# A change to a kernel

A Trainium2 kernel in Tile. Each change is traced through the code before it is run; then its result is given, and at the end why.

## The inputs

From the reference program:

~~~python
D_MODEL = 1024
BATCH = 1
SEQ = 1024
DEPTH = 2
CHUNK = 64
N_MIXERS = 3
ALPHA = (2.0 * DEPTH) ** 0.25
BETA = (8.0 * DEPTH) ** -0.25
LN_EPS = 1e-5
RMS_EPS = 1e-6
SC_WIDTH = 3
MLA_HEADS = 8
QK_NOPE = 128
QK_ROPE = 64
V_HEAD = 128
Q_LORA = 3 * D_MODEL // 8
KV_LORA = D_MODEL // 4
ROPE_THETA = 10000.0
Q_BLOCK = 128
CONF_WIDTH = 31
D_FF = 4 * D_MODEL
N_A = len(range(0, DEPTH, N_MIXERS))
N_B = len(range(1, DEPTH, N_MIXERS))
N_C = len(range(2, DEPTH, N_MIXERS))
kernel_name = "hybrid_chunk_causal_deepnorm_trunk"
_drawn_inputs = setup_inputs
def setup_inputs(seed: int = 0) -> dict:
    key = jax.random.key(seed)
    ks = iter(jax.random.split(key, 40))
    D = D_MODEL
    gain = lambda shape: 1.0 + 0.02 * jax.random.normal(next(ks), shape, jnp.float32)
    bias = lambda shape: 0.02 * jax.random.normal(next(ks), shape, jnp.float32)
    return {
        "x": jax.random.normal(next(ks), (BATCH, SEQ, D), jnp.float32),
        "sc_w_in": _normal(next(ks), (N_A, D, 3 * D), D),
        "sc_conv_w": _normal(next(ks), (N_A, SC_WIDTH, D), SC_WIDTH),
        "sc_w_out": _normal(next(ks), (N_A, D, D), D, BETA),
        "mla_w_dq": _normal(next(ks), (N_B, D, Q_LORA), D),
        "mla_g_q": gain((N_B, Q_LORA)),
        "mla_w_uq": _normal(next(ks), (N_B, Q_LORA, MLA_HEADS * (QK_NOPE + QK_ROPE)), Q_LORA),
        "mla_w_dkv": _normal(next(ks), (N_B, D, KV_LORA + QK_ROPE), D),
        "mla_g_kv": gain((N_B, KV_LORA)),
        "mla_w_uk": _normal(next(ks), (N_B, KV_LORA, MLA_HEADS, QK_NOPE), KV_LORA),
        "mla_w_uv": _normal(next(ks), (N_B, KV_LORA, MLA_HEADS, V_HEAD), KV_LORA, BETA),
        "mla_w_o": _normal(next(ks), (N_B, MLA_HEADS * V_HEAD, D), MLA_HEADS * V_HEAD, BETA),
        "cf_w_pw1": _normal(next(ks), (N_C, D, 2 * D), D),
        "cf_b_pw1": bias((N_C, 2 * D)),
        "cf_dw_w": _normal(next(ks), (N_C, CONF_WIDTH, D), CONF_WIDTH),
        "cf_dw_b": bias((N_C, D)),
        "cf_norm_g": gain((N_C, D)),
        "cf_norm_b": bias((N_C, D)),
        "cf_w_pw2": _normal(next(ks), (N_C, D, D), D, BETA),
        "cf_b_pw2": bias((N_C, D)),
        "ff_w1": _normal(next(ks), (DEPTH, D, D_FF), D, BETA),
        "ff_w2": _normal(next(ks), (DEPTH, D_FF, D), D_FF, BETA),
        "ln_mix_g": gain((DEPTH, D)),
        "ln_mix_b": bias((DEPTH, D)),
        "ln_ff_g": gain((DEPTH, D)),
        "ln_ff_b": bias((DEPTH, D)),
    }
def setup_inputs(seed=0):
    import zlib
    import numpy as np
    out = dict(_drawn_inputs(seed))
    spreads = {}
    factors = {'mla_w_dq': 3.478,
     'mla_g_q': 8.0,
     'mla_w_uq': 3.49,
     'mla_w_dkv': 2.8,
     'mla_g_kv': 8.0,
     'mla_w_uk': 3.812}
    for name, (base, spread) in spreads.items():
        noise = np.random.default_rng([zlib.crc32(name.encode()), seed]).standard_normal(out[name].shape)
        drawn = base * np.exp(spread * noise) if base else spread * noise
        out[name] = __import__('jax').numpy.asarray(drawn.astype(out[name].dtype))
    for name, factor in factors.items():
        out[name] = (out[name] * factor).astype(out[name].dtype)
    return out
~~~

## The kernel

This version passes the check below.

~~~python
import concourse.bass as bass
import concourse.tile as tile
from concourse import mybir
from concourse.masks import make_identity
from concourse._compat import with_exitstack
F32 = mybir.dt.float32
F32R = mybir.dt.float32r
AF = mybir.ActivationFunctionType
ALU = mybir.AluOpType
AX = mybir.AxisListType
P = 128
T = 1024
D = 1024
NT = T // P
NK = D // P
HB = 512
HEADS = 8
DEPTH = 2
ALPHA = (2.0 * DEPTH) ** 0.25
LN_EPS = 1e-5
RMS_EPS = 1e-6
Q_LORA = 384
KV_LORA = 256
DFF = 4096
NF = DFF // P
SCALE = (128 + 64) ** -0.5
NEG = -3.0e38
GV_LN = 0
GV_CONV = 48
GV_GQ = 72
GV_GKV = 75
GV_N = 77
@with_exitstack
def trunk_kernel(ctx, tc, x, xT, w_sci, w_sco, w_lat, w_qk, w_rv, w_o, w_f1, w_f2, gvec, grow, rope, out):
    nc = tc.nc
    sb = ctx.enter_context(tc.tile_pool(name="sb", bufs=1))
    banks = []
    nb = [8]
    def psum(name):
        return tc.tile_pool(name=name, bufs=1, space=bass.MemoryType.PSUM, reuse_waits="tile")
    dr = ctx.enter_context(tc.tile_pool(name="dr", bufs=1, space=bass.MemoryType.DRAM))
    work = []
    def stage_pool(name):
        pool = tc.tile_pool(name=name, bufs=1, reuse_waits="tile")
        work.append(pool.__enter__())
        return pool
    NACT = 34
    def act1(dtype=F32R):
        return sb.tile([P, 2 * HB], dtype, tag="act", bufs=NACT, name="act")
    def act():
        t = act1()
        return t[:, 0:HB], t[:, HB:2 * HB]
    def tmp(w=T):
        return work[-1].tile([P, w], F32, tag="tmp", bufs=4, name="tmp")
    def row(w=HB):
        return sb.tile([P, w], F32, tag="row", bufs=4, name="row")
    def stat(w=8):
        return sb.tile([P, w], F32, tag="stat", bufs=6, name="stat")
    def xrt():
        return act1(F32)
    def psA():
        return banks[-1].tile([P, T], F32, tag="pA", bufs=2, name="pA")
    def psB():
        return banks[-1].tile([P, HB], F32, tag="pB", bufs=nb[0], name="pB")
    def split(src, hi, lo):
        nc.scalar.copy(hi, src)
        nc.vector.tensor_tensor(lo, src, hi.bitcast(F32), op=ALU.subtract)
    def wpair():
        t = work[-1].tile([P, 2 * T], F32R, tag="w", bufs=5, name="w")
        return t[:, 0:T], t[:, T:2 * T]
    def hbt():
        return work[-1].tile([P, HB], F32, tag="half", bufs=14, name="half")
    def fpair():
        t = work[-1].tile([P, 2 * HB], F32R, tag="fp", bufs=8, name="fp")
        return t[:, 0:HB], t[:, HB:2 * HB]
    def piece(src, w=T):
        wh, wl = wpair()
        for a in range(0, w, HB):
            b = min(w, a + HB)
            raw = work[-1].tile([P, HB], F32, tag="raw", bufs=2, name="raw")
            nc.sync.dma_start(raw[:, 0:b - a], src[:, a:b])
            split(raw[:, 0:b - a], wh[:, a:b], wl[:, a:b])
        return wh, wl
    def mm3(ps, lhs, rhs, first, last):
        (lh, ll), (rh, rl) = lhs, rhs
        nc.tensor.matmul(ps, lh, rh, start=first, stop=False)
        nc.tensor.matmul(ps, lh, rl, start=False, stop=False)
        nc.tensor.matmul(ps, ll, rh, start=False, stop=last)
    def cols(pr, a, b):
        return pr[0][:, a:b], pr[1][:, a:b]
    ident = sb.tile([P, P], F32, name="ident")
    make_identity(nc, ident)
    ones = sb.tile([P, 1], F32, name="ones")
    nc.vector.memset(ones, 1.0)
    gv = sb.tile([P, GV_N], F32, name="gv")
    nc.gpsimd.dma_start(gv, gvec)
    eps = sb.tile([P, 1], F32, name="eps")
    nc.vector.memset(eps, LN_EPS)
    warm = stat()
    nc.scalar.activation(warm[:, 0:1], eps, AF.Sqrt)
    def proj(ps, wp, k0, nk, rhs):
        for k in range(nk):
            mm3(ps, cols(wp, k0 + k * P, k0 + (k + 1) * P), rhs[k], k == 0, k == nk - 1)
    def token_out(t, lhs, wps, xr, first):
        n = len(lhs)
        c = slice((t % 4) * P, (t % 4 + 1) * P)
        for d in range(2):
            s = slice(d * HB, (d + 1) * HB)
            ps = psB()
            for i in range(n):
                lh, ll = lhs[i]
                mm3(ps, (lh[:, c], ll[:, c]), cols(wps[i], d * HB, (d + 1) * HB), i == 0, i == n - 1)
            if first:
                nc.vector.scalar_tensor_tensor(xr[:, s], xr[:, s], ALPHA, ps, op0=ALU.mult, op1=ALU.add)
            else:
                nc.vector.tensor_tensor(xr[:, s], xr[:, s], ps, op=ALU.add)
    def newton(r, v, t):
        nc.vector.tensor_tensor(t, r, r, op=ALU.mult)
        nc.vector.tensor_tensor(t, t, v, op=ALU.mult)
        nc.vector.tensor_scalar(t, t, -0.5, 1.5, op0=ALU.mult, op1=ALU.add)
        nc.vector.tensor_tensor(r, r, t, op=ALU.mult)
    def ln_stats(xr):
        s = stat(24)
        st = s[:, 0:12].rearrange("p (a b) -> p a b", a=2)
        for d in range(2):
            nc.vector.bn_stats(st[:, d], xr[:, d * HB:(d + 1) * HB])
        mv = s[:, 12:14]
        nc.vector.bn_aggr(mv, st)
        var, r, t = mv[:, 1:2], s[:, 14:15], s[:, 15:16]
        nc.scalar.activation(t, var, AF.Sqrt, bias=eps)
        nc.vector.reciprocal(r, t)
        nc.vector.tensor_scalar(t, var, LN_EPS, r, op0=ALU.add, op1=ALU.mult)
        nc.vector.tensor_scalar(t, t, r, -0.5, op0=ALU.mult, op1=ALU.mult)
        nc.vector.tensor_scalar(r, t, 1.5, r, op0=ALU.add, op1=ALU.mult)
        return mv[:, 0:1], r, s
    def ln_z(xr):
        mu, r, _ = ln_stats(xr)
        nc.vector.tensor_scalar(xr, xr, mu, r, op0=ALU.subtract, op1=ALU.mult)
    def ln_T(l, half, k, xrs, y, cut):
        ps = psB()
        for j in range(4):
            nc.tensor.transpose(ps[:, j * P:(j + 1) * P], xrs[half * 4 + j][:, k * P:(k + 1) * P], ident)
        nc.scalar.activation(y, ps, AF.Identity, scale=gv[:, l * 16 + k:l * 16 + k + 1],
                             bias=gv[:, l * 16 + 8 + k:l * 16 + 9 + k])
        if not cut:
            return None
        h, lo = act()
        split(y, h, lo)
        return h, lo
    def ln_rows(l):
        gr = []
        for i in range(2):
            for d in range(2):
                r = row()
                nc.gpsimd.dma_start(r, grow[2 * l + i:2 * l + i + 1, d * HB:(d + 1) * HB].broadcast_to([P, HB]))
                gr.append(r)
        return gr
    def ln_affine(xr, gr, engs):
        for d in range(2):
            s = slice(d * HB, (d + 1) * HB)
            engs[d].tensor_tensor(xr[:, s], xr[:, s], gr[d], op=ALU.mult)
            engs[d].tensor_tensor(xr[:, s], xr[:, s], gr[2 + d], op=ALU.add)
    class Stage:
        def __init__(self, keep):
            self.xt = [[None] * NK, [None] * NK]
            self.keep = keep
            self.y = [None] * NK
            self.todo = []
        def pump(self, n):
            for _ in range(min(n, len(self.todo))):
                self.todo.pop(0)()
        def add_T(self, l, half, xrs, order=range(NK)):
            def mk(k):
                def f():
                    if self.keep:
                        if self.y[k] is None:
                            self.y[k] = act1(F32)
                        y = self.y[k][:, half * HB:(half + 1) * HB]
                    else:
                        y = act1(F32)[:, 0:HB]
                    self.xt[half][k] = ln_T(l, half, k, xrs, y, not (self.keep and half and k < 4))
                return f
            self.todo += [mk(k) for k in order]
    def last_chunk(l, lhs_of, wps, xrs, first, zs):
        st = Stage(True)
        for t in range(NT):
            token_out(t, lhs_of(t), wps, xrs[t], first)
            ln_z(xrs[t])
            nc.gpsimd.dma_start(zs[t * P:(t + 1) * P], xrs[t])
            if t == 3:
                st.add_T(l, 0, xrs)
            if t > 3:
                st.pump(4)
        st.add_T(l, 1, xrs, (4, 5, 6, 7, 0, 1, 2, 3))
        return st
    NPAIR = NF // 2
    LEAD = 4
    def ffn(l, lnl, st, zs, hs, out_l, finish):
        xc = {1: st.xt[0][0:4], 2: st.xt[0][4:8]}
        raw = {}
        s1w = {}
        held = {}
        def load(p):
            raw[p] = [act1(F32), act1(F32)]
            for i in range(2):
                nc.sync.dma_start(raw[p][i], w_f1[l, p + NPAIR * i])
        def sums(p):
            (a11, a12), (a21, a22) = [(r[:, 0:HB], r[:, HB:T]) for r in raw[p]]
            s1 = s1w[p] = hbt()
            nc.gpsimd.tensor_tensor(s1, a21, a22, op=ALU.add)
            nc.gpsimd.tensor_tensor(a21, a11, a21, op=ALU.subtract)
            nc.gpsimd.tensor_tensor(a11, s1, a11, op=ALU.subtract)
            nc.gpsimd.tensor_tensor(a12, a12, a11, op=ALU.subtract)
        def operand(p, k):
            r1, r2 = raw[p]
            src = {1: r1[:, 0:HB], 2: r1[:, HB:T], 3: r1[:, HB:T], 4: r2[:, HB:T], 5: s1w.get(p),
                   6: r1[:, 0:HB], 7: r2[:, 0:HB]}[k]
            wh, wl = fpair()
            split(src, wh, wl)
            return wh, wl
        def product(p, k):
            wp = operand(p, k)
            ps = psB()
            for j in range(4):
                mm3(ps, cols(wp, j * P, (j + 1) * P), xc[k][j], j == 0, j == 3)
            return ps
        def add(o, a, b, op=ALU.add):
            nc.vector.tensor_tensor(o, a, b, op=op)
        def begin(p):
            s1 = hbt()
            nc.scalar.copy(s1, product(p, 1))
            c11 = hbt()
            add(c11, s1, product(p, 2))
            held[p] = [s1, c11, None]
        def rest(p):
            s1, c11, c12 = held.pop(p)
            ps = product(p, 6)
            if c12 is None:
                u2 = hbt()
                add(u2, s1, ps)
                u3 = hbt()
                add(u3, u2, product(p, 7))
                ps = product(p, 5)
                add(u2, u2, ps)
                c22 = hbt()
                add(c22, u3, ps)
                add(u2, u2, product(p, 3))
                c12 = u2
            else:
                add(c12, c12, ps)
                u3 = s1
                add(u3, s1, ps)
                add(u3, u3, product(p, 7))
                ps = product(p, 5)
                add(c12, c12, ps)
                c22 = hbt()
                add(c22, u3, ps)
            c21 = u3
            add(c21, u3, product(p, 4), ALU.subtract)
            a11, a21, a12, a22 = c11, c12, c21, c22
            for a in (a11, a21, a22, a12):
                nc.scalar.activation(a, a, AF.Relu)
                nc.scalar.activation(a, a, AF.Square)
            s1 = hbt()
            add(s1, a21, a22)
            s2 = hbt()
            add(s2, s1, a11, ALU.subtract)
            s3 = a21
            add(s3, a11, a21, ALU.subtract)
            s4 = hbt()
            add(s4, a12, s2, ALU.subtract)
            for k, a in ((1, a11), (4, a22), (5, s1), (6, s2), (7, s3), (2, a12), (3, s4)):
                nc.gpsimd.dma_start(hs[k, p], a)
        def combine(j):
            b11, b12 = st.y[j][:, 0:HB], st.y[j][:, HB:T]
            b21, b22 = st.y[j + 4][:, 0:HB], st.y[j + 4][:, HB:T]
            for k, o, a, b in ((5, b11, b12, b11), (7, b12, b22, b12), (6, b22, b22, b11), (4, b21, b22, b21)):
                (nc.gpsimd if k == 7 else nc.vector).tensor_tensor(o, a, b, op=ALU.subtract)
                h, lo = act()
                split(o, h, lo)
                xc.setdefault(k, []).append((h, lo))
        for p in range(LEAD):
            load(p)
        for p in range(LEAD):
            begin(p)
            st.pump(2)
            sums(p)
        st.pump(len(st.todo))
        xc[3] = st.xt[1][4:8]
        for p in range(LEAD):
            held[p][2] = hbt()
            add(held[p][2], held[p][0], product(p, 3))
            combine(p)
        for p in range(LEAD):
            rest(p)
            raw.pop(p)
        for p in range(LEAD, NPAIR):
            load(p)
            begin(p)
            sums(p)
            rest(p)
            raw.pop(p)
        gr = ln_rows(lnl)
        xrs = []
        for t in range(NT):
            xr = xrt()
            nc.sync.dma_start(xr, zs[t * P:(t + 1) * P])
            ln_affine(xr, gr, (nc.gpsimd, nc.gpsimd))
            xrs.append(xr)
        ta = [act1(F32) for _ in range(NPAIR // 2)]
        tb = [act1(F32) for _ in range(NPAIR // 2)]
        st2 = Stage(False)
        def second(k, p):
            sl = slice((p % 2) * HB, (p % 2 + 1) * HB)
            a, b = ta[p // 2][:, sl], tb[p // 2][:, sl]
            r, c = {1: (0, 0), 2: (1, 0), 5: (0, 1), 6: (1, 1), 3: (1, 1), 7: (0, 1), 4: (1, 0)}[k]
            w = a if k == 1 else b if k == 3 else hbt()
            nc.sync.dma_start(w, w_f2[l, p + NPAIR * r, :, c * HB:(c + 1) * HB])
            if k == 5:
                nc.gpsimd.tensor_tensor(a, w, a, op=ALU.subtract)
                w = a
            elif k == 6:
                nc.gpsimd.tensor_tensor(a, w, a, op=ALU.subtract)
                w = a
            elif k == 7:
                nc.gpsimd.tensor_tensor(b, b, w, op=ALU.subtract)
                w = b
            elif k == 4:
                nc.gpsimd.tensor_tensor(a, a, w, op=ALU.subtract)
                w = a
            wp = fpair()
            split(w, *wp)
            return wp
        parts = {1: ((0, 0), (0, 1), (1, 0), (1, 1)), 2: ((0, 0),), 5: ((0, 1), (1, 1)),
                 6: ((0, 1), (1, 0), (1, 1)), 3: ((0, 1),), 7: ((1, 0), (1, 1)), 4: ((1, 0),)}
        for k in (1, 2, 5, 6, 3, 7, 4):
            pss = [psB() for _ in range(4)]
            for p in range(NPAIR):
                hr = hbt()
                nc.sync.dma_start(hr, hs[k, p])
                hh, hl = act()
                split(hr, hh, hl)
                wp = second(k, p)
                for j in range(4):
                    c = slice(j * P, (j + 1) * P)
                    mm3(pss[j], (hh[:, c], hl[:, c]), wp, p == 0, p == NPAIR - 1)
                if k in (7, 4) and p >= 3:
                    st2.pump(1)
            for j in range(4):
                for i, d in parts[k]:
                    o = xrs[4 * i + j][:, d * HB:(d + 1) * HB]
                    if k == 1:
                        nc.vector.scalar_tensor_tensor(o, o, ALPHA, pss[j], op0=ALU.mult, op1=ALU.add)
                    else:
                        nc.vector.tensor_tensor(o, o, pss[j], op=ALU.subtract if k == 4 else ALU.add)
                if k in (3, 4):
                    finish(4 * (k == 4) + j, xrs)
            if k in (3, 4) and out_l is not None:
                st2.add_T(out_l, int(k == 4), xrs)
        return st2, xrs
    scope = psum("p0")
    banks.append(scope.__enter__())
    stage = stage_pool("s0")
    zs = [dr.tile([T, D], F32, name="z%d" % i) for i in range(2)]
    hs = {(k, p): dr.tile([P, HB], F32, name="h%d_%d" % (k, p)) for k in range(1, 8) for p in range(NPAIR)}
    xt0 = [[None] * NK, [None] * NK]
    xraw = []
    def load_xt(half, k):
        if half == 0:
            xraw.append(act1(F32))
        r = xraw[k][:, half * HB:(half + 1) * HB]
        nc.scalar.dma_start(r, xT[k * P:(k + 1) * P, half * HB:(half + 1) * HB])
    def split_xt(half, k):
        r = xraw[k][:, half * HB:(half + 1) * HB]
        h, lo = act()
        split(r, h, lo)
        xt0[half][k] = (h, lo)
    def gate(c, half, psc, psh, psb, carry):
        cy = tmp()
        ct, y = cy[:, 0:HB], cy[:, HB:T]
        nc.scalar.copy(ct, psc)
        u = row(HB + 2)
        if half == 0:
            nc.vector.memset(u[:, 0:2], 0.0)
        else:
            nc.vector.tensor_copy(u[:, 0:2], carry[:, HB:HB + 2])
        nc.vector.tensor_tensor(u[:, 2:HB + 2], ct, psh, op=ALU.mult)
        w = lambda i: gv[:, GV_CONV + 8 * i + c:GV_CONV + 8 * i + c + 1]
        nc.vector.tensor_scalar(y, u[:, 0:HB], w(0), None, op0=ALU.mult)
        nc.vector.scalar_tensor_tensor(y, u[:, 1:HB + 1], w(1), y, op0=ALU.mult, op1=ALU.add)
        nc.vector.scalar_tensor_tensor(y, u[:, 2:HB + 2], w(2), y, op0=ALU.mult, op1=ALU.add)
        nc.vector.tensor_tensor(y, y, psb, op=ALU.mult)
        h, lo = act()
        split(y, h, lo)
        return (h, lo), u
    yt = {}
    wraw = [act1(F32) for _ in range(3)]
    wps = [wpair() for _ in range(3)]
    for q in range(4):
        sl = slice(q * 256, (q + 1) * 256)
        load_xt(0, 2 * q)
        for i, m in enumerate((8, 16, 0)):
            nc.sync.dma_start(wraw[i][:, sl], w_sci[m][:, sl])
        load_xt(0, 2 * q + 1)
        split_xt(0, 2 * q)
        for i in range(3):
            split(wraw[i][:, sl], wps[i][0][:, sl], wps[i][1][:, sl])
        split_xt(0, 2 * q + 1)
    for k in range(NK):
        load_xt(1, k)
    for k in range(NK):
        split_xt(1, k)
    carry = None
    for half in range(2):
        pss = [psB() for _ in range(3)]
        for k in range(NK):
            for i in range(3):
                mm3(pss[i], cols(wps[i], k * P, (k + 1) * P), xt0[half][k], k == 0, k == NK - 1)
        yt[0, half], carry = gate(0, half, *pss, carry)
    xrs = [xrt() for _ in range(NT)]
    for t in range(NT):
        nc.vector.tensor_copy(xrs[t][:, 0:1], carry[:, 0:1])
        nc.gpsimd.dma_start(xrs[t], x[t * P:(t + 1) * P])
    def sc_channel(c):
        wp = [piece(w_sci[m]) for m in (8 + c, 16 + c, c)]
        carry = None
        for half in range(2):
            pss = [psB() for _ in range(3)]
            for i in range(3):
                proj(pss[i], wp[i], 0, NK, xt0[half])
            yt[c, half], carry = gate(c, half, *pss, carry)
    for c in range(1, 5):
        sc_channel(c)
    wso = [piece(w_sco[i]) for i in range(4)]
    for t in range(NT):
        token_out(t, [yt[i, t // 4] for i in range(4)], wso, xrs[t], True)
    for c in range(5, 8):
        sc_channel(c)
    wso = [piece(w_sco[4 + i]) for i in range(4)]
    st = last_chunk(0, lambda t: [yt[4 + i, t // 4] for i in range(4)], wso, xrs, False, zs[0])
    stage.__exit__(None, None, None)
    stage = stage_pool("s1")
    spill = dr.tile([T, D], F32, name="spill")
    def keep_z(t, xrs):
        ln_z(xrs[t])
        nc.gpsimd.dma_start(spill[t * P:(t + 1) * P], xrs[t])
    st, xrs = ffn(0, 0, st, zs[0], hs, 1, keep_z)
    stage.__exit__(None, None, None)
    stage = stage_pool("s2")
    XT = st.xt
    lat = {}
    acc = {}
    def latent(i, half, wp):
        ps = psB()
        proj(ps, wp, 0, NK, XT[half])
        if i == 5:
            return ps
        hs = slice(half * HB, (half + 1) * HB)
        if half == 0:
            lat[i] = act1(F32)
            if i in (0, 3):
                acc[i // 3] = act1(F32)
        lat[i, half] = lat[i][:, hs]
        nc.scalar.copy(lat[i, half], ps)
        a = acc[i // 3][:, hs]
        if i in (0, 3):
            nc.scalar.activation(a, ps, AF.Square)
        else:
            sq = tmp(HB)
            nc.scalar.activation(sq, ps, AF.Square)
            nc.vector.tensor_tensor(a, a, sq, op=ALU.add)
    def rms_rstd(g, half, n):
        ps = psB()
        for j in range(4):
            c = half * HB + j * P
            nc.tensor.matmul(ps[:, j:j + 1], acc[g][:, c:c + P], ones, start=True, stop=True)
        s = stat(24)
        v, r, t = s[:, 0:4], s[:, 4:8], s[:, 8:12]
        nc.vector.tensor_scalar(v, ps[:, 0:4], 1.0 / n, RMS_EPS, op0=ALU.mult, op1=ALU.add)
        nc.scalar.activation(t, v, AF.Sqrt)
        nc.vector.reciprocal(r, t)
        newton(r, v, t)
        return r
    def rms_scale(rs, half, ids, gcol):
        r = psB()
        for j in range(4):
            nc.tensor.matmul(r[:, j * P:(j + 1) * P], rs[:, j:j + 1].broadcast_to([P, P]), ident,
                             start=True, stop=True)
        o = []
        for j, i in enumerate(ids):
            y = tmp(HB)
            nc.vector.scalar_tensor_tensor(y, lat[i, half], gv[:, gcol + j:gcol + j + 1], r,
                                           op0=ALU.mult, op1=ALU.mult)
            h, lo = act()
            split(y, h, lo)
            o.append((h, lo))
        return o
    lw = [piece(w_lat[i]) for i in range(3)]
    for i in range(3):
        latent(i, 0, lw[i])
        st.pump(4)
    for i in range(3):
        latent(i, 1, lw[i])
    ropes = []
    for i in range(2):
        for half in range(2):
            r = row()
            nc.gpsimd.dma_start(r, rope[i, :, half * HB:(half + 1) * HB])
            ropes.append(r)
    def rotate(ps, half):
        ab = tmp()
        a, b = ab[:, 0:HB], ab[:, HB:T]
        for j in range(4):
            k = j ^ 1
            nc.scalar.copy(b[j * 32:(j + 1) * 32], ps[k * 32:(k + 1) * 32])
        nc.vector.tensor_tensor(a, ropes[half], ps, op=ALU.mult)
        nc.vector.tensor_tensor(b, b, ropes[2 + half], op=ALU.mult)
        nc.vector.tensor_tensor(a, a, b, op=ALU.add)
        return a
    lw = [piece(w_lat[i]) for i in range(3, 6)]
    kpe = []
    latent(3, 0, lw[0])
    rs = [rms_rstd(0, half, Q_LORA) for half in range(2)]
    latent(3, 1, lw[0])
    cq = [rms_scale(rs[half], half, (0, 1, 2), GV_GQ) for half in range(2)]
    for half in range(2):
        latent(4, half, lw[1])
    for half in range(2):
        ps = latent(5, half, lw[2])
        if half == 0:
            rs = [rms_rstd(1, i, KV_LORA) for i in range(2)]
        h, lo = act()
        split(rotate(ps, half), h, lo)
        kpe.append((h, lo))
    ckv = [rms_scale(rs[half], half, (3, 4), GV_GKV) for half in range(2)]
    hw = {}
    qn, kn, qp, vv = {}, {}, {}, {}
    def evac(ps):
        h, lo = act()
        split(ps, h, lo)
        return h, lo
    def load_qk(h):
        hw["qk", h] = piece(w_qk[h], 640)
    def load_rv(j):
        hw["rv", j] = piece(w_rv[j], 896)
    def do_q(h, half):
        ps = psB()
        proj(ps, hw["qk", h], 0, 3, cq[half])
        qn[h, half] = evac(ps)
    def do_k(h, half):
        ps = psB()
        proj(ps, hw["qk", h], 384, 2, ckv[half])
        kn[h, half] = evac(ps)
    def do_rope(j, half):
        ps = psB()
        proj(ps, hw["rv", j], 0, 3, cq[half])
        a = rotate(ps, half)
        for e in range(2):
            s, o = slice(64 * e, 64 * e + 64), slice(64 - 64 * e, 128 - 64 * e)
            if half == 0:
                qp[2 * j + e] = act1()
            t = qp[2 * j + e][:, half * HB:(half + 1) * HB]
            nc.scalar.copy(t[s], a[s])
            nc.vector.tensor_tensor(t[o], a[s], t[s].bitcast(F32), op=ALU.subtract)
            qp[2 * j + e, half] = t
    def do_v(j, i):
        ps = psB()
        for n in range(2):
            kb = 2 * i + n
            for k in range(2):
                ch, cl = ckv[kb // 4][k]
                c = slice((kb % 4) * P, (kb % 4 + 1) * P)
                mm3(ps[:, n * 256:(n + 1) * 256], (ch[:, c], cl[:, c]),
                    cols(hw["rv", j], 384 + 256 * k, 640 + 256 * k), k == 0, k == 1)
        vv[j, i] = evac(ps)
    def proj_units(h):
        u = [lambda: load_qk(h)]
        if h % 2 == 0:
            u.append(lambda: load_rv(h // 2))
        u += [lambda half=half: do_q(h, half) for half in range(2)]
        if h % 2 == 0:
            u += [lambda half=half: do_rope(h // 2, half) for half in range(2)]
        u += [lambda half=half: do_k(h, half) for half in range(2)]
        if h % 2 == 0:
            u += [lambda i=i: do_v(h // 2, i) for i in range(4)]
        return u
    def score(h, qb):
        L = (qb + 1) * P
        ps = psB() if L <= HB else psA()
        c = slice((qb % 4) * P, (qb % 4 + 1) * P)
        qh, ql = (a[:, c] for a in qn[h, qb // 4])
        qr = qp[h, qb // 4][:, c]
        for half in range(2):
            n = min(max(L - half * HB, 0), HB)
            if n == 0:
                continue
            n = max(n, 256)
            o = ps[:, half * HB:half * HB + n]
            kh, kl = (a[:, 0:n] for a in kn[h, half])
            rh, rl = (a[:, 0:n] for a in kpe[half])
            nc.tensor.matmul(o, qh, kh, start=True, stop=False)
            nc.tensor.matmul(o, qh, kl, start=False, stop=False)
            nc.tensor.matmul(o, ql, kh, start=False, stop=False)
            nc.tensor.matmul(o, qr, rh, start=False, stop=False)
            nc.tensor.matmul(o, qr, rl, start=False, stop=True)
        nc.vector.memset(ps[0:64, L - 64:L], NEG)
        s = stat()
        nc.vector.reduce_max(s[:, 0:1], ps[:, 0:L], axis=AX.X)
        nc.vector.tensor_scalar(s[:, 1:2], s[:, 0:1], -SCALE, None, op0=ALU.mult)
        p = tmp()
        nc.scalar.activation(p[:, 0:L], ps[:, 0:L], AF.Exp, bias=s[:, 1:2], scale=SCALE, accum_out=s[:, 2:3])
        nc.vector.reciprocal(s[:, 3:4], s[:, 2:3])
        nc.vector.tensor_scalar(p[:, 0:L], p[:, 0:L], s[:, 3:4], None, op0=ALU.mult)
        return p
    pt = {}
    def transp(h, qb, p):
        g = qb // 2
        o = (qb % 2) * P
        if (h, g) not in pt:
            pt[h, g] = []
            for _ in range((2 * g + 1) // 4 + 1):
                a, b = wpair()
                pt[h, g].append((a.rearrange("p (k q) -> p k q", k=4), b.rearrange("p (k q) -> p k q", k=4)))
            kb = 2 * g + 1
            for a in pt[h, g][kb // 4]:
                nc.gpsimd.memset(a[:, kb % 4, 0:P].bitcast(F32), 0.0)
        for q4 in range(0, qb + 1, 4):
            n = min(4, qb + 1 - q4)
            ps = psB()
            for j in range(n):
                nc.tensor.transpose(ps[:, j * P:(j + 1) * P], p[:, (q4 + j) * P:(q4 + j + 1) * P], ident)
            a, b = pt[h, g][q4 // 4]
            src = ps[:, 0:n * P].rearrange("p (k q) -> p k q", k=n)
            split(src, a[:, 0:n, o:o + P], b[:, 0:n, o:o + P])
    oT = {}
    def pv(h, g):
        if h not in oT:
            oT[h] = xrt()
        ps = psB()
        n = 2 * g + 2
        e = (h % 2) * P
        for kb in range(n):
            vh, vl = vv[h // 2, kb // 2]
            c = slice((kb % 2) * 256 + e, (kb % 2) * 256 + e + P)
            a, b = pt[h, g][kb // 4]
            mm3(ps[:, 0:256], (vh[:, c], vl[:, c]), (a[:, kb % 4], b[:, kb % 4]), kb == 0, kb == n - 1)
        nc.scalar.copy(oT[h][:, g * 256:(g + 1) * 256], ps[:, 0:256])
    for f in proj_units(0):
        f()
    nxt = proj_units(1)
    for _ in range(3):
        nxt.pop(0)()
    scope.__exit__(None, None, None)
    scope = psum("p1")
    banks.append(scope.__enter__())
    nb[0] = 4
    units = [(h, qb) for h in range(HEADS) for qb in range(NT)]
    ot = {}
    wo = []
    xrs = []
    def split_o(h):
        for half in range(2):
            ot[h, half] = evac(oT[h][:, half * HB:(half + 1) * HB])
    def residual(gr):
        xr = xrt()
        t = len(xrs)
        nc.gpsimd.dma_start(xr, spill[t * P:(t + 1) * P])
        ln_affine(xr, gr, (nc.vector, nc.gpsimd))
        xrs.append(xr)
    def out_units():
        gr = ln_rows(1)
        u = [lambda h=h: split_o(h) for h in range(4)]
        u += [lambda: wo.append(piece(w_o[len(wo)])) for _ in range(4)]
        for t in range(NT):
            u.append(lambda: residual(gr))
            u.append(lambda t=t: token_out(t, [ot[i, t // 4] for i in range(4)], wo, xrs[t], True))
        return u
    ps_ = {}
    fill = []
    pend = []
    LAG = 2
    def turn(j):
        h, qb = units[j]
        transp(h, qb, ps_.pop(j))
        if qb % 2 == 1:
            pend.append((h, qb // 2))
    for i, (h, qb) in enumerate(units):
        if qb == 0:
            while fill:
                fill.pop(0)()
            fill = nxt if h == 0 else proj_units(h + 1) if h + 1 < HEADS else out_units()
        ps_[i] = score(h, qb)
        for _ in range(3):
            if fill:
                fill.pop(0)()
        while pend:
            pv(*pend.pop(0))
        if i >= LAG:
            turn(i - LAG)
    for j in range(len(units) - LAG, len(units)):
        turn(j)
        while pend:
            pv(*pend.pop(0))
    while fill:
        fill.pop(0)()
    scope.__exit__(None, None, None)
    scope = psum("p2")
    banks.append(scope.__enter__())
    nb[0] = 8
    for h in range(4, 8):
        split_o(h)
    wo = [piece(w_o[4 + i]) for i in range(4)]
    st = last_chunk(2, lambda t: [ot[4 + i, t // 4] for i in range(4)], wo, xrs, False, zs[1])
    stage.__exit__(None, None, None)
    stage = stage_pool("s3")
    ogr = []
    def emit(t, xrs):
        if not ogr:
            ogr.extend(ln_rows(3))
        gr = ogr
        xr = xrs[t]
        mu, r, s = ln_stats(xr)
        nc.vector.tensor_scalar(s[:, 17:18], mu, r, -1.0, op0=ALU.mult, op1=ALU.mult)
        for d in range(2):
            c = slice(d * HB, (d + 1) * HB)
            if t == NT - 1 or (t == NT - 2 and d == 0):
                nc.vector.scalar_tensor_tensor(xr[:, c], xr[:, c], mu, gr[d], op0=ALU.subtract, op1=ALU.mult)
                nc.vector.scalar_tensor_tensor(xr[:, c], xr[:, c], r, gr[2 + d], op0=ALU.mult, op1=ALU.add)
            else:
                nc.scalar.activation(xr[:, c], xr[:, c], AF.Identity, scale=r, bias=s[:, 17:18])
                (nc.gpsimd if d else nc.vector).tensor_tensor(xr[:, c], xr[:, c], gr[d], op=ALU.mult)
                nc.gpsimd.tensor_tensor(xr[:, c], xr[:, c], gr[2 + d], op=ALU.add)
            (nc.scalar if t == NT - 1 and d == 0 else nc.sync).dma_start(out[t * P:(t + 1) * P, c], xr[:, c])
    ffn(1, 2, st, zs[1], hs, None, emit)
    stage.__exit__(None, None, None)
    scope.__exit__(None, None, None)
def layout(inputs):
    import numpy as np
    c = np.ascontiguousarray
    g = {k: np.asarray(v) for k, v in inputs.items()}
    f = np.float32
    def ktile(w):
        kk, m = w.shape
        return c(w.reshape(kk // P, P, m).transpose(1, 0, 2).reshape(P, kk // P * m))
    def mtile(w):
        kk, m = w.shape
        return c(w.reshape(kk // P, P, m // P, P).transpose(2, 1, 0, 3).reshape(m // P, P, kk))
    x = g["x"][0]
    dkv = g["mla_w_dkv"][0]
    kpe = dkv[:, KV_LORA:]
    lat = np.concatenate([g["mla_w_dq"][0], dkv[:, :KV_LORA], kpe, kpe], 1)
    uq = g["mla_w_uq"][0].reshape(Q_LORA, HEADS, 192)
    uk, uv = g["mla_w_uk"][0], g["mla_w_uv"][0]
    w_qk = np.stack([np.concatenate([ktile(uq[:, h, :P]), ktile(uk[:, h])], 1) for h in range(HEADS)])
    w_rv = np.stack([np.concatenate([ktile(uq[:, 2 * j:2 * j + 2, P:].reshape(Q_LORA, P)),
                                     ktile(uv[:, 2 * j:2 * j + 2].reshape(KV_LORA, 2 * P))], 1)
                     for j in range(HEADS // 2)])
    lns = [g["ln_mix_g"][0], g["ln_mix_b"][0], g["ln_ff_g"][0], g["ln_ff_b"][0],
           g["ln_mix_g"][1], g["ln_mix_b"][1], g["ln_ff_g"][1], g["ln_ff_b"][1]]
    col = lambda v: v.reshape(-1, P).T
    gvec = np.concatenate([col(v) for v in lns[:6]] + [col(g["sc_conv_w"][0][i]) for i in range(3)]
                          + [col(g["mla_g_q"][0]), col(g["mla_g_kv"][0])], 1)
    inv = (10000.0 ** (-np.arange(0, 64, 2, dtype=np.float64) / 64)).astype(f)
    ang = (np.arange(T, dtype=f)[:, None] * inv[None, :]).astype(np.float64)
    cos, sin = np.cos(ang).astype(f).T, np.sin(ang).astype(f).T
    rope = np.stack([np.concatenate([cos] * 4), np.concatenate([-sin, sin, -sin, sin])])
    return {
        "in_x": c(x), "in_xT": c(x.T), "in_w_sci": mtile(g["sc_w_in"][0]),
        "in_w_sco": c(g["sc_w_out"][0].reshape(NK, P, D)), "in_w_lat": mtile(lat),
        "in_w_qk": c(w_qk), "in_w_rv": c(w_rv), "in_w_o": c(g["mla_w_o"][0].reshape(NK, P, D)),
        "in_w_f1": np.stack([mtile(w) for w in g["ff_w1"]]), "in_w_f2": c(g["ff_w2"].reshape(DEPTH, NF, P, D)),
        "in_gvec": c(gvec), "in_grow": np.stack(lns), "in_rope": c(rope),
    }
def kernel(**inputs):
    import numpy as np
    import concourse.bacc as bacc
    from concourse.bass_utils import run_bass_kernel_spmd
    nc = bacc.Bacc("TRN2", target_bir_lowering=False, num_devices=1)
    arrays = layout(inputs)
    args = [nc.dram_tensor(n, a.shape, mybir.dt.from_np(a.dtype), kind="ExternalInput").ap()
            for n, a in arrays.items()]
    args.append(nc.dram_tensor("out_0", (T, D), F32, kind="ExternalOutput").ap())
    with tile.TileContext(nc) as tc:
        trunk_kernel(tc, *args)
    r = run_bass_kernel_spmd(nc, [arrays], core_ids=[0])
    return r.results[0]["out_0"].reshape(1, T, D)
~~~

## The check

Each version is built for the chip and then run in the instruction-level simulator with its race detector on. The run must end, and the outputs must be finite and agree with the reference within bounds. A version can fail by a data race, a semaphore race, a deadlock, NaN or inf, wrong values, a read of memory that it has not written, or a refusal by the build. The simulator fills memory that was never written with NaN and refuses most reads of bytes that still belong to an earlier tile. Tile gives a tile its slot at its first write; tiles of one tag take their slots in the order in which the code first writes them, while other ready work may be reordered; a deadlock over slots is found when the kernel is built. The race detector takes semaphore waits and drains, with what follows from them, as order. Queue order serves between TensorE's matmuls and transposes, except in the row-tile case below; on another engine it does not order a compute instruction's write after an earlier compute instruction's read, whatever the distance. It also counts as data races, when nothing orders them, two engines on one PSUM bank and 32-partition quadrant, reads included; two matmuls from different row tiles of one tiling mode into one bank and quadrant; and two Pool instructions in which different Q7 cores both read or both write the same 16 partitions, the cores being counted from each operand's start partition. A wait on an engine's compute instruction covers its earlier compute instructions. Most reads of SBUF or PSUM bytes last written under another tensor's name are refused, padding included.

## Change 1, to the kernel above

~~~diff
--- before.py
+++ after.py
@@ -71,7 +71,7 @@
     def hbt():
         return work[-1].tile([P, HB], F32, tag="half", bufs=14, name="half")
     def fpair():
-        t = work[-1].tile([P, 2 * HB], F32R, tag="fp", bufs=8, name="fp")
+        t = work[-1].tile([P, 2 * HB], F32R, tag="fp", bufs=9, name="fp")
         return t[:, 0:HB], t[:, HB:2 * HB]
     def piece(src, w=T):
         wh, wl = wpair()
@@ -270,7 +270,7 @@
             s4 = hbt()
             add(s4, a12, s2, ALU.subtract)
             for k, a in ((1, a11), (4, a22), (5, s1), (6, s2), (7, s3), (2, a12), (3, s4)):
-                nc.gpsimd.dma_start(hs[k, p], a)
+                nc.sync.dma_start(hs[k, p], a)
         def combine(j):
             b11, b12 = st.y[j][:, 0:HB], st.y[j][:, HB:T]
             b21, b22 = st.y[j + 4][:, 0:HB], st.y[j + 4][:, HB:T]
@@ -292,12 +292,15 @@
             add(held[p][2], held[p][0], product(p, 3))
             combine(p)
         for p in range(LEAD):
+            if p >= 2:
+                load(p + 2)
             rest(p)
             raw.pop(p)
         for p in range(LEAD, NPAIR):
-            load(p)
             begin(p)
             sums(p)
+            if p + 2 < NPAIR:
+                load(p + 2)
             rest(p)
             raw.pop(p)
         gr = ln_rows(lnl)
~~~

### Trace

1. The hunks, in order.
 - `fpair`: tag "fp" goes from `bufs=8` to `bufs=9`, in the stage pool `work[-1]`; each tile is [128, 1024] F32R.
 - `rest`: the seven stores into `hs[k, p]` move from the gpsimd queue to the sync queue; sources are "half" tiles.
 - Main loops of `ffn`: `load(p)` leaves the second loop. `load(p + 2)` enters the LEAD loop at p = 2, 3 and the second loop between `sums(p)` and `rest(p)`; tag "act", 34 slots.

2. Space for the larger "fp" tag. Does it fit, in bytes per partition?
 - Pool "sb", open throughout: act 34 × 4096 = 139264; row 4 × 2056 = 8224 (the maximum is `row(HB + 2)`, 514 floats); stat 6 × 96 = 576 (`stat(24)`); ident 512; ones 4; gv 77 × 4 = 308; eps 4. Sum 148892 before padding.
 - Pools "s1" and "s3" hold only what `ffn` and its callbacks take from `work[-1]`: half 14 × 2048 = 28672 and fp. Before: 8 × 4096 = 32768, stage 61440, total 210332. After: 9 × 4096 = 36864, stage 65536, total 214428.
 - The Trainium skill's SBUF page gives 224 KiB active per partition less 16 KiB of DMA-descriptor scratch, about 208 KiB usable: 212992.
 - The old total leaves 2660 bytes. The new one is over by 1436, and rounding row, gv, ones and eps up only adds to it.

3. Could the stage pool be smaller at that moment? `stage.__exit__` closes "s0" before `stage_pool("s1")`, so "s0" is already left out. Tag "w" is absent, since `ffn` calls no `piece`. The "sb" tags live to the end through `ctx.enter_context`. For comparison, "s0" is w 5 × 8192 + tmp 4 × 4096 + raw 2 × 2048 = 61440, exactly the old "s1" size. Nothing printed gives back 1436 bytes. "s1" does not fit, nor does "s3".

4. Stores on the sync queue. Is `hs` in order with its later readers? Source "half" and destination `hs[k, p]` are tiles, and `nc.sync.dma_start(hr, hs[k, p])` reads the same tile, so Tile places a semaphore wait. No transpose or cast is asked of this DMA; F32 to F32 is legal from sync. The next writer of the "half" slot waits for the store's completion. This closes.

5. Coverage of loads. The initial loop loads 0 to 3; the LEAD loop at p = 2 and 3 loads 4 and 5; the second loop at p = 4 loads 6, at p = 9 loads 11, at p = 13 loads 15; p = 14 and 15 fail `p + 2 < NPAIR`. Each `raw[p]` is written before `begin(p)` and popped after `rest(p)`. Nothing is read unwritten.

6. Slots of "act": do the earlier loads close a cycle? After the combines, `xc` holds 7 × 4 = 28 tiles, one per hi/lo pair.
 - Before them: y 8, xt 12, raw 8 make 28, and each `combine` adds 4 and frees 2. The count would reach 36, with a transient 37 in `combine(3)`, so three raw tiles must be freed by operand splits of `rest(0)` and `rest(1)` running ahead. Those splits take "fp" slots in code order 6, 7, 5, 4 per p. The fifth split frees the third raw tile, within 8 or 9 slots.
 - "half" has the same shape: 12 held plus 4 `s1w` is 16 against 14, and operand 5 of `rest(0)` and `rest(1)` frees two, by the seventh split.
 - `load(4)` is first written after `rest(1)`'s code: 28 + raw 2 and 3 (4) + 2 = 34. `load(5)`: raw 3 and 4 (4), plus 2, again 34. Middle trip p = 9: raw 9 and 10, plus `load(11)`, 34. At p = 13, raw 13 and 14 plus 15, 34.
 - The count just reaches `NACT`, and each needed release belongs to earlier code that does not wait on the new load. No cycle.

7. Overwrites. `load(p + 2)` takes slots released by raw p − 1 (raw 0 to 2 by the LEAD loads), whose last readers are splits on ScalarE and VectorE; Tile makes the DMA wait for them. `sums(p)` on gpsimd still follows `begin(p)`'s splits of a11 and a12, by Tile's tracked write-after-read. PSUM use and order of `psB` are untouched.

8. Weighing. The reordered loads fit 34 slots exactly, and the queue move is ordered. The ninth "fp" slot is the one fault, and it is met on every schedule, at allocation: 214428 bytes against 212992. The residual doubt is the exact usable limit, which is given only as approximate. The forecast is that the build refuses the kernel for lack of SBUF space.

Verdict before the run: the build refuses it (chance of passing: 10 in 100).

### Result

The version was refused by the build.

~~~text
ValueError: Not enough space for pool "s1" with 64 kb per partition, max_allocated=0 in MemoryType.SB. There was 62.28125 kb per partition left
  Pool allocated at kernel.py:45
  line 787, in kernel: trunk_kernel(tc, *args)
~~~

## Trying a fix

Step 2 found this fault: pool "s1" asks 64 kb, 28 for "half" and 36 for nine "fp" slots, against 62.28125 left, 1760 bytes short. The `bufs=9` line is the fault; the repair tried here returns that slot. Cutting "half" instead would risk a slot deadlock.

~~~diff
--- before.py
+++ after.py
@@ -72,5 +72,5 @@
         return work[-1].tile([P, HB], F32, tag="half", bufs=14, name="half")
     def fpair():
-        t = work[-1].tile([P, 2 * HB], F32R, tag="fp", bufs=9, name="fp")
+        t = work[-1].tile([P, 2 * HB], F32R, tag="fp", bufs=8, name="fp")
         return t[:, 0:HB], t[:, HB:2 * HB]
     def piece(src, w=T):
~~~

With eight "fp" slots both "s1" and "s3" take 60 kb, inside 62.28125. The early loads and the sync stores stay. The fifth and seventh splits of the first two `rest` calls still fit eight slots, so `combine(3)` gets its room. The remaining risk is "act", which `load(p + 2)` fills to exactly 34; every release it needs comes from earlier code, so a pass is likely. Chance of passing: 88 in 100.

The patched version passed the check.

The run confirms that both stage pools fit and that the early loads and sync stores pass together; no run tested either alone, and the patched version was not run on a chip. The patch cures the fault for the check. It gives up one part of the change, the ninth "fp" slot; the same helper serves "s1" and "s3", so no other place needs mending. Whether a smaller "half" would deadlock was not run.

## Why change 1 failed

The deciding rule, that the pools open at once must fit one partition's usable bytes, comes from the message. The Trainium skill's SBUF page supplies the approximate limit of 208 KiB. Before the change the stage pool took 61440 bytes and fitted with 2336 to spare, less than one "fp" slot. The store and load moves add no pool space.

On a chip. The build refuses this version, so no program exists and nothing reaches a chip.

The trace in hindsight. The forecast was right. Step 2 decided it, and step 3 confirmed that "s0" was already closed and "w" absent.

Step 2's shortage of 1436 is before rounding, as it says; the message gives 1760. The sum leaves 64100 bytes where 63776 were left; rounding is the likely source of at least part of the 324, but no printed line accounts for all of it. The result settles step 8's doubt about the approximate limit.

Step 7 is false in "raw 0 to 2 by the LEAD loads": by step 6's own count three raw tiles, both of raw 0 and one of raw 1, already went to the combines. The pass of the patched version bears out the conclusions of steps 4 to 6 for eight "fp" slots, not for nine.

To carry over. When a tag's `bufs` grows in an SBUF pool, add up every SBUF pool open at that time, in bytes per partition, against the usable limit. One added 4096-byte slot exceeded the 2336 bytes that were spare here.
